# A change to a kernel

A Trainium2 kernel in Tile for eight cores. Each change is traced through the code before it is run; then its result is given, and at the end why.

## The inputs

From the reference program:

~~~python
D_MODEL = 1024
BATCH = 1
SEQ = 512
DEPTH = 2
GLA_HEADS = 4
GLA_DK = D_MODEL // 2 // GLA_HEADS
GLA_DV = D_MODEL // GLA_HEADS
GLA_GATE_RANK = 16
GLA_TAU = 16.0
GLA_CHUNK = 64
NSA_HEADS = 16
NSA_GROUPS = 4
NSA_HPG = NSA_HEADS // NSA_GROUPS
NSA_HEAD_DIM = D_MODEL // NSA_HEADS
CMP_BLOCK = 32
CMP_STRIDE = 16
CMP_HIDDEN = 256
SLC_BLOCK = 64
SLC_TOP_N = 16
WINDOW = 512
Q_BLOCK = 128
ROPE_THETA = 500000.0
ROT_DIM = NSA_HEAD_DIM // 4
N_EXPERTS = 16
N_EXPERT_GROUPS = 4
EXPERTS_PER_GROUP = N_EXPERTS // N_EXPERT_GROUPS
TOP_K = 2
D_FF_EXPERT = D_MODEL // 4
DN_ALPHA = (2 * DEPTH) ** 0.25
DN_BETA = (8 * DEPTH) ** -0.25
LN_EPS = 1e-5
NEG = -1e30
BIG = 1e30
N_GLA_LAYERS = (DEPTH + 1) // 2
N_NSA_LAYERS = DEPTH // 2
GLA_IN = 2 * GLA_HEADS * GLA_DK + 2 * GLA_HEADS * GLA_DV + GLA_GATE_RANK
NSA_IN = NSA_HEADS * NSA_HEAD_DIM + 6 * NSA_GROUPS * NSA_HEAD_DIM + 3 * NSA_HEADS
kernel_name = 'hybrid_gla_nsa_moe_deepnorm'
_drawn_inputs = setup_float32
def setup_float32(seed: int = 0) -> dict:
    key = jax.random.key(0)
    ks = jax.random.split(key, 20)
    f32 = jnp.float32
    def nrm(k, shape, scale):
        return jax.random.normal(k, shape, f32) * scale
    D = D_MODEL
    nG, nN = N_GLA_LAYERS, N_NSA_LAYERS
    cmp_in = CMP_BLOCK * NSA_HEAD_DIM
    return {
        'x': nrm(ks[0], (BATCH, SEQ, D), 1.0),
        'gla_w_in': nrm(ks[1], (nG, D, GLA_IN), D ** -0.5),
        'gla_w_gate_up': nrm(ks[2], (nG, GLA_GATE_RANK, GLA_HEADS * GLA_DK), GLA_GATE_RANK ** -0.5),
        'gla_b_gate': nrm(ks[3], (nG, GLA_HEADS * GLA_DK), 0.1),
        'gla_norm_g': 1.0 + nrm(ks[4], (nG, GLA_DV), 0.02),
        'gla_w_out': nrm(ks[5], (nG, GLA_HEADS * GLA_DV, D), DN_BETA * (GLA_HEADS * GLA_DV) ** -0.5),
        'nsa_w_in': nrm(ks[6], (nN, D, NSA_IN), D ** -0.5),
        'nsa_w_cmp_k1': nrm(ks[7], (nN, cmp_in, CMP_HIDDEN), cmp_in ** -0.5),
        'nsa_w_cmp_k2': nrm(ks[8], (nN, CMP_HIDDEN, NSA_HEAD_DIM), CMP_HIDDEN ** -0.5),
        'nsa_w_cmp_v1': nrm(ks[9], (nN, cmp_in, CMP_HIDDEN), cmp_in ** -0.5),
        'nsa_w_cmp_v2': nrm(ks[10], (nN, CMP_HIDDEN, NSA_HEAD_DIM), CMP_HIDDEN ** -0.5),
        'nsa_cmp_pe': nrm(ks[11], (nN, CMP_BLOCK, NSA_HEAD_DIM), 0.1),
        'nsa_w_out': nrm(ks[12], (nN, NSA_HEADS * NSA_HEAD_DIM, D), DN_BETA * (NSA_HEADS * NSA_HEAD_DIM) ** -0.5),
        'moe_w_router': nrm(ks[13], (D, N_EXPERTS), D ** -0.5),
        'moe_b_router': nrm(ks[14], (N_EXPERTS,), 0.01),
        'moe_w_gate': nrm(ks[15], (DEPTH, N_EXPERTS, D, D_FF_EXPERT), D ** -0.5),
        'moe_w_up': nrm(ks[16], (DEPTH, N_EXPERTS, D, D_FF_EXPERT), D ** -0.5),
        'moe_w_down': nrm(ks[17], (DEPTH, N_EXPERTS, D_FF_EXPERT, D), DN_BETA * D_FF_EXPERT ** -0.5),
        'ln_g': 1.0 + nrm(ks[18], (DEPTH, 2, D), 0.02),
        'ln_b': nrm(ks[19], (DEPTH, 2, D), 0.02),
    }
def setup_float32(seed=0):
    import zlib
    import numpy as np
    out = dict(_drawn_inputs(seed))
    spreads = {}
    factors = {'gla_norm_g': 4.232, 'nsa_cmp_pe': 5.331}
    for name, (base, spread) in spreads.items():
        noise = np.random.default_rng([zlib.crc32(name.encode()), seed]).standard_normal(out[name].shape)
        drawn = base * np.exp(spread * noise) if base else spread * noise
        out[name] = __import__('jax').numpy.asarray(drawn.astype(out[name].dtype))
    for name, factor in factors.items():
        out[name] = (out[name] * factor).astype(out[name].dtype)
    return out
def setup_inputs():
    return {k: jnp.asarray(v).astype(jnp.bfloat16) for k, v in setup_float32(0).items()}
~~~

## The kernel

This version passes the check below.

~~~python
import numpy as np
import ml_dtypes
from concourse import mybir
import concourse.bass as bass
BF = mybir.dt.bfloat16
F32 = mybir.dt.float32
F32R = mybir.dt.float32r
F16 = mybir.dt.float16
AF = mybir.ActivationFunctionType
OP = mybir.AluOpType
AX = mybir.AxisListType
G8 = [list(range(8))]
ALPHA = 4.0 ** 0.25
EPS = 1e-5
ALL = ("core_a", "core_b", "hbm")
def input_shard_spec():
    return {
        "moe_w_gate": (None, ALL, None, None),
        "moe_w_up": (None, ALL, None, None),
        "moe_w_down": (None, ALL, None, None),
        "gla_norm_g": (None, "hbm"),
        "gla_b_gate": (None, ("core_a", "core_b")),
        "gla_w_gate_up": (None, None, ("core_a", "core_b")),
    }
class Pack:
    def __init__(self):
        self.parts, self.off, self.n = [], {}, 0
    def add(self, name, arr):
        a = np.asarray(arr, np.float32)
        p = a.shape[0]
        a = a.reshape(p, -1)
        full = np.zeros((128, a.shape[1]), np.float32)
        full[:p] = a
        self.off[name] = (self.n, a.shape[1])
        self.parts.append(full)
        self.n += a.shape[1]
    def data(self):
        return np.concatenate(self.parts, axis=1)
def build_consts():
    cb, cf = Pack(), Pack()
    i = np.arange(128)
    cb.add("ident", np.eye(128))
    gm = ((i[:, None] // 64 == i[None, :] // 64) & (i[None, :] >= i[:, None])).astype(np.float32)
    cb.add("gmask", gm)
    cb.add("ones", np.ones((128, 128)))
    tri = ((i[:, None] // 64 == i[None, :] // 64) & (i[:, None] < i[None, :])).astype(np.float32)
    cb.add("tri", tri)
    cb.add("maskq", np.where(i[None, :] <= i[:, None], 0.0, -1e30))
    cb.add("maskk", np.where(i[:, None] <= i[None, :], 0.0, -1e30))
    rst = np.ones((128, 512))
    rst[:, ::64] = 0.0
    cb.add("reset", rst)
    cf.add("identf", np.eye(128))
    cf.add("pair", (i[:, None] % 64 == i[None, :] % 64) * 0.5)
    cf.add("iota", np.broadcast_to(np.arange(32.0), (128, 32)))
    e = np.arange(4)
    cf.add("tie", np.broadcast_to((e[None, :] < e[:, None]).astype(np.float32).reshape(1, 16), (128, 16)))
    cf.add("mhalf", np.full((128, 1), -0.5))
    half = 8
    inv = np.power(np.float32(500000.0), -np.arange(half, dtype=np.float32) * np.float32(2.0 / 16)).astype(np.float32)
    pos = (np.arange(4)[None, :] * 128 + i[:, None]).astype(np.float32)
    ang = pos[:, :, None] * inv[None, None, :]
    cf.add("cos", np.cos(ang))
    cf.add("sin", np.sin(ang))
    cpos = (np.arange(31) * 16 + 31).astype(np.float32)
    cang = cpos[:, None] * inv[None, :]
    cf.add("ccos", np.cos(cang))
    cf.add("csin", np.sin(cang))
    q = np.arange(4)[None, :] * 128 + i[:, None]
    cend = np.arange(31) * 16 + 31
    cm = np.where(cend[None, None, :] <= q[:, :, None], 0.0, -1e30)
    cf.add("cmask", cm)
    cf.add("cany", (q >= 31).astype(np.float32))
    return cb, cf
def kernel(tc, ins, outs):
    nc = tc.nc
    out = outs[0]
    cbp, cfp = build_consts()
    cb_d = nc.inline_tensor(cbp.data().astype(ml_dtypes.bfloat16), name="cbdata")
    cf_d = nc.inline_tensor(cfp.data().astype(np.float32), name="cfdata")
    V, S, P, T = nc.vector, nc.scalar, nc.gpsimd, nc.tensor
    from contextlib import ExitStack
    with ExitStack() as es:
        wp = es.enter_context(tc.sbuf_pool(name="wp", bufs=1))
        sp = es.enter_context(tc.sbuf_pool(name="sp", bufs=1))
        wk = es.enter_context(tc.sbuf_pool(name="wk", bufs=2))
        w1 = es.enter_context(tc.sbuf_pool(name="w1", bufs=1))
        pp = es.enter_context(tc.psum_pool(name="pp", bufs=8))
        def ps(shape, dt=F32):
            return pp.tile(shape, dt, name="ps", tag="ps")
        pid = nc.sync.partition_id()
        hd = nc.sync.snap(pid // 2)
        c128 = nc.sync.snap(pid * 128)
        h128 = nc.sync.snap(hd * 128)
        cb = wp.tile([128, cbp.n], BF, name="cb")
        cf = wp.tile([128, cfp.n], F32, name="cf")
        def CB(name, p=128):
            o, n = cbp.off[name]
            return cb[0:p, o:o + n]
        def CF(name, p=128):
            o, n = cfp.off[name]
            return cf[0:p, o:o + n]
        xb = wp.tile([128, 4, 1024], BF, name="xb", tag="xb")
        for i in range(4):
            nc.sync.dma_start(out=xb[:, i, :], in_=ins["x"][0, i * 128:(i + 1) * 128, :])
            if i == 0:
                nc.scalar.dma_start(out=cb[:], in_=cb_d[:, :])
                nc.scalar.dma_start(out=cf[:], in_=cf_d[:, :])
        wi = ins["gla_w_in"]
        def wslice(name, src, n):
            t = wp.tile([128, 8, n], BF, name=name)
            nc.sync.dma_start(out=t[:], in_=src.rearrange("(k p) n -> p k n", p=128))
            return t
        w_gl = wslice("w_gl", wi[0, :, 2048:2064], 16)
        w_gu = wp.tile([17, 128], BF, name="w_gu")
        nc.sync.dma_start(out=w_gu[0:16], in_=ins["gla_w_gate_up"][0])
        nc.sync.dma_start(out=w_gu[16:17], in_=ins["gla_b_gate"][0:1])
        ng = wp.tile([128, 1], BF, name="ng")
        nc.sync.dma_start(out=ng[:], in_=ins["gla_norm_g"][0].unsqueeze(1))
        w_k = wslice("w_k", wi[0, :, bass.ds(h128 + 512, 128)], 128)
        w_q = wslice("w_q", wi[0, :, bass.ds(h128, 128)], 128)
        w_v = wslice("w_v", wi[0, :, bass.ds(c128 + 1024, 128)], 128)
        w_r = wslice("w_r", wi[0, :, bass.ds(c128 + 2064, 128)], 128)
        xres = wp.tile([128, 512], BF, name="xres")
        for h in range(2):
            nc.sync.dma_start(out=xres[h * 64:(h + 1) * 64, :], in_=ins["x"][0, bass.ds(pid * 64, 64), h * 512:(h + 1) * 512])
        lng = wp.tile([128, 4, 512], BF, name="lng")
        lnb = wp.tile([128, 4, 512], BF, name="lnb")
        for h in range(2):
            for t, nm in ((lng, "ln_g"), (lnb, "ln_b")):
                src = ins[nm].rearrange("l s d -> (l s) d")[:, h * 512:(h + 1) * 512]
                nc.sync.dma_start(out=t[h * 64:(h + 1) * 64], in_=src.unsqueeze(0).broadcast_to([64, 4, 512]))
        wrb = wp.tile([128, 8, 16], BF, name="wrb")
        nc.sync.dma_start(out=wrb[:], in_=ins["moe_w_router"][:, :].rearrange("(k p) n -> p k n", p=128))
        brb = wp.tile([128, 16], BF, name="brb")
        nc.sync.dma_start(out=brb[:], in_=ins["moe_b_router"][:].unsqueeze(0).broadcast_to([128, 16]))
        def wload(name, src, n, step=4, tag=None):
            k = src.shape[0] // 128
            t = wp.tile([128, k, n], BF, name=name, tag=tag or name)
            v = src.rearrange("(k p) n -> p k n", p=128)
            for a in range(0, k, step):
                b = min(k, a + step)
                nc.sync.dma_start(out=t[:, a:b], in_=v[:, a:b])
            return t
        gwo = wload("gwo", ins["gla_w_out"][0], 1024, 2)
        moew = []
        def load_moe(l):
            r = []
            for e in range(2):
                r.append((wload("wg%d%d" % (l, e), ins["moe_w_gate"][l, e], 256, 4, "wg%d" % e),
                          wload("wu%d%d" % (l, e), ins["moe_w_up"][l, e], 256, 4, "wu%d" % e),
                          wload("wd%d%d" % (l, e), ins["moe_w_down"][l, e], 1024, 1, "wd%d" % e)))
            moew.append(r)
        load_moe(0)
        nwi = ins["nsa_w_in"]
        w_nk = wp.tile([128, 8, 512], BF, name="w_nk")
        nc.sync.dma_start(out=w_nk[:, :, 0:128], in_=nwi[0, :, bass.ds(c128, 128)].rearrange("(k p) n -> p k n", p=128))
        h64 = nc.sync.snap(hd * 64)
        for b, o in enumerate((0, 1, 2, 4, 3, 5)):
            nc.sync.dma_start(out=w_nk[:, :, 128 + b * 64:192 + b * 64],
                              in_=nwi[0, :, bass.ds(h64 + (1024 + 256 * o), 64)].rearrange("(k p) n -> p k n", p=128))
        w_ng = wslice("w_ng", nwi[0, :, bass.ds(pid * 6 + 2560, 6)], 6)
        w_c1 = wp.tile([128, 32, 256], BF, name="w_c1")
        for a in range(0, 32, 8):
            for j, nm in enumerate(("nsa_w_cmp_k1", "nsa_w_cmp_v1")):
                nc.sync.dma_start(out=w_c1[j * 64:(j + 1) * 64, a:a + 8],
                                  in_=ins[nm][0].rearrange("(t d) n -> d t n", d=64)[:, a:a + 8])
        w_c2 = wp.tile([128, 2, 2, 64], BF, name="w_c2")
        for j, nm in enumerate(("nsa_w_cmp_k2", "nsa_w_cmp_v2")):
            nc.sync.dma_start(out=w_c2[:, j], in_=ins[nm][0].rearrange("(m p) n -> p m n", p=128))
        pe_t = wp.tile([32, 64], BF, name="pe_t")
        nc.sync.dma_start(out=pe_t[:], in_=ins["nsa_cmp_pe"][0])
        nwo = wload("nwo", ins["nsa_w_out"][0], 1024, 2, "gwo")
        load_moe(1)
        ident = CB("ident")
        identh = wp.tile([128, 128], F16, name="identh")
        V.tensor_copy(identh[:], ident)
        wr = wp.tile([128, 8, 16], F32, name="wr")
        V.tensor_copy(wr[:], wrb[:])
        br = wp.tile([128, 16], F32, name="br")
        V.tensor_copy(br[:], brb[:])
        ngf = wp.tile([128, 1], F32, name="ngf")
        V.tensor_copy(ngf[:], ng[:])
        def exchange(dst, src, pat, repeat=False):
            with tc.collective(replica_groups=G8, shared_outs=[dst], sems=1) as cc:
                (r,) = cc.sems
                kw = {"repeat" if repeat else "rearrange": pat}
                n = cc.remote_dma_broadcast_einops(dst, src, remote_sem=r, **kw)
                cc.wait_inc(r, n, acquire=[dst])
        ges = ExitStack()
        gp = ges.enter_context(tc.sbuf_pool(name="gp", bufs=1))
        xT = gp.tile([128, 8, 512], BF, name="xT")
        for i in range(4):
            pt = ps([128, 8, 128], BF)
            for k in range(8):
                T.transpose(pt[:, k], xb[:, i, k * 128:(k + 1) * 128], ident)
            V.tensor_copy(xT[:, 0:4, i * 128:(i + 1) * 128], pt[:, 0:4])
            S.copy(xT[:, 4:8, i * 128:(i + 1) * 128], pt[:, 4:8])
        def proj(w, m):
            p = ps([128, 512])
            for k in range(8):
                T.matmul(p[0:m], w[:, k, :], xT[:, k, :], start=(k == 0), stop=(k == 7))
            return p
        p_gl = proj(w_gl, 16)
        glT = gp.tile([17, 512], BF, name="glT")
        V.memset(glT[:], 1.0)
        V.tensor_copy(glT[0:16], p_gl[0:16])
        p_lg = ps([128, 512])
        T.matmul(p_lg[:], w_gu[:], glT[:], start=True, stop=True)
        def log_sigmoid(dst, src, name):
            ab = gp.tile([128, 512], F32, name=name)
            S.activation(ab[:], src, AF.Abs)
            S.activation(ab[:], ab[:], AF.Exp, scale=-1.0)
            S.activation(ab[:], ab[:], AF.Ln, bias=1.0)
            V.scalar_tensor_tensor(dst, src, 0.0, ab[:], OP.min, OP.subtract)
        mn = gp.tile([128, 512], F32, name="mn")
        log_sigmoid(mn[:], p_lg[:], "ab")
        cum = gp.tile([128, 512], F32, name="cum")
        V.tensor_tensor_scan(cum[:], CB("reset"), mn[:], 0.0, OP.mult, OP.add)
        eb = gp.tile([128, 512], F32, name="eb")
        enb = gp.tile([128, 512], F32, name="enb")
        S.activation(enb[:], cum[:], AF.Exp, scale=-1.0 / 16)
        S.activation(eb[:], cum[:], AF.Exp, scale=1.0 / 16)
        p_k = proj(w_k, 128)
        p_q = proj(w_q, 128)
        kx = gp.tile([128, 512], F32R, name="kx")
        V.tensor_tensor(kx[:], p_k[:], enb[:], OP.mult)
        qd = gp.tile([128, 512], F32R, name="qd")
        V.scalar_tensor_tensor(qd[:], p_q[:], 128.0 ** -0.5, eb[:], OP.mult, OP.mult)
        p_v = ps([128, 4, 128])
        for i in range(4):
            for k in range(8):
                T.matmul(p_v[:, i], xT[:, k, i * 128:(i + 1) * 128], w_v[:, k, :], start=(k == 0), stop=(k == 7))
        vt = gp.tile([128, 4, 128], F32R, name="vt")
        S.copy(vt[:], p_v[:])
        p_r = proj(w_r, 128)
        th = gp.tile([128, 512], F32, name="th")
        log_sigmoid(th[:], p_r[:], "ab2")
        S.activation(th[:], th[:], AF.Exp)
        ur = gp.tile([128, 512], F32, name="ur")
        V.scalar_tensor_tensor(ur[:], p_r[:], ngf[:], th[:], OP.mult, OP.mult)
        p_kt = ps([128, 4, 128])
        for i in range(4):
            T.transpose(p_kt[:, i], kx[:, i * 128:(i + 1) * 128].bitcast(F32), CF("identf"))
        kxt = gp.tile([128, 4, 128], F32R, name="kxt")
        V.tensor_copy(kxt[:], p_kt[:])
        p_a = ps([128, 4, 128])
        for i in range(4):
            T.matmul(p_a[:, i], kx[:, i * 128:(i + 1) * 128], qd[:, i * 128:(i + 1) * 128], start=True, stop=True)
        at = gp.tile([128, 4, 128], F32R, name="at")
        V.tensor_tensor(at[:], p_a[:], CB("gmask").unsqueeze(1).broadcast_to([128, 4, 128]), OP.mult)
        st = gp.tile([128, 7, 128], F32, name="st")
        sb = gp.tile([128, 7, 128], F32R, name="sb")
        p_kv = [ps([128, 4, 128]) for _ in range(2)]
        for n in range(7):
            lo = (n % 2) * 64
            pk = p_kv[n % 2][:, n // 2]
            T.matmul(pk, kxt[lo:lo + 64, n // 2, :], vt[lo:lo + 64, n // 2, :], start=True, stop=True)
            if n == 0:
                V.tensor_copy(st[:, 0], pk)
            else:
                V.scalar_tensor_tensor(st[:, n], st[:, n - 1], eb[:, n * 64 - 1:n * 64], pk, OP.mult, OP.add)
            S.activation(sb[:, n], st[:, n], AF.Copy, scale=eb[:, n * 64 + 63:n * 64 + 64])
        p_o = ps([128, 512])
        for i in range(4):
            T.matmul(p_o[:, i * 128:(i + 1) * 128], vt[:, i], at[:, i], start=True, stop=False, skip_group_check=True)
            for n in (2 * i, 2 * i + 1):
                if n > 0:
                    T.matmul(p_o[:, n * 64:(n + 1) * 64], sb[:, n - 1], qd[:, n * 64:(n + 1) * 64],
                             start=False, stop=True, skip_group_check=True)
        sq = gp.tile([128, 512], BF, name="sq")
        S.activation(sq[:], p_o[:], AF.Square)
        p_ss = ps([128, 512])
        T.matmul(p_ss[:], CB("ones"), sq[:], start=True, stop=True)
        gm = gp.tile([128, 8, 128], F32, name="gm")
        V.tensor_tensor(gm[:, :, 0:64], p_o[:].rearrange("p (s t) -> p s t", s=8),
                        ur[:].rearrange("p (s t) -> p s t", s=8), OP.mult)
        S.copy(gm[:, :, 64:128], p_ss[:].rearrange("p (s t) -> p s t", s=8))
        grx = gp.tile([128, 8, 128], F32, name="grx")
        exchange(grx[:], gm[:], "R p S f -> S p R f")
        g5 = grx[:].rearrange("p (h m) f -> p h m f", m=2)
        ss = gp.tile([128, 4, 64], F32, name="ss")
        V.tensor_tensor(ss[:], g5[:, :, 0, 64:128], g5[:, :, 1, 64:128], OP.add)
        V.tensor_scalar(ss[:], ss[:], 1.0 / 256, EPS, OP.mult, OP.add)
        S.activation(ss[:], ss[:], AF.Ln)
        S.activation(ss[:], ss[:], AF.Exp, scale=-0.5)
        og = gp.tile([128, 8, 64], F16, name="og")
        V.tensor_tensor(og[:].rearrange("p (h m) t -> p h m t", m=2), g5[:, :, :, 0:64],
                        ss[:].unsqueeze(2).broadcast_to([128, 4, 2, 64]), OP.mult)
        def wout(o8, w):
            p = ps([128, 512])
            for s in range(8):
                for h in range(2):
                    T.matmul(p[h * 64:(h + 1) * 64, :], o8[:, s, :], w[:, s, h * 512:(h + 1) * 512],
                             start=(s == 0), stop=(s == 7), skip_group_check=True)
            return p
        def layer_norm(pz, res, idx, name, dt=F32):
            z = sp.tile([128, 512], F32, name="z", tag="z")
            V.scalar_tensor_tensor(z[:], res, ALPHA, pz, OP.mult, OP.add)
            b6 = sp.tile([128, 6], F32, name="b6", tag="b6")
            V.bn_stats(b6[:], z[:])
            mv = sp.tile([128, 2], F32, name="mv", tag="mv")
            V.bn_aggr(mv[:], b6[:])
            V.scalar_tensor_tensor(mv[:, 1:2], mv[:, 0:1], mv[:, 0:1], mv[:, 1:2], OP.mult, OP.add)
            pm = ps([128, 2])
            T.matmul(pm[:], CF("pair"), mv[:], start=True, stop=True)
            mu = sp.tile([128, 4], F32, name="mu", tag="mu")
            V.tensor_copy(mu[:, 0:2], pm[:])
            V.scalar_tensor_tensor(mu[:, 2:3], mu[:, 0:1], mu[:, 0:1], mu[:, 1:2], OP.mult, OP.subtract)
            V.tensor_scalar(mu[:, 2:3], mu[:, 2:3], -1.0, EPS, OP.mult, OP.add)
            P.tensor_tensor(mu[:, 3:4], mu[:, 2:3], CF("mhalf")[:, 0:1], OP.pow)
            y = sp.tile([128, 512], dt, name=name)
            V.tensor_scalar(z[:], z[:], mu[:, 0:1], mu[:, 3:4], OP.subtract, OP.mult)
            V.tensor_tensor(z[:], z[:], lng[:, idx, :], OP.mult)
            V.tensor_tensor(y[:], z[:], lnb[:, idx, :], OP.add)
            return y
        def moe(l, x1):
            xh = sp.tile([128, 512], F16, name="xh", tag="xh")
            S.copy(xh[:], x1[:])
            pt = ps([128, 4, 128])
            for j in range(4):
                T.transpose(pt[:, j], x1[:, j * 128:(j + 1) * 128], CF("identf"))
            xt4 = sp.tile([128, 4, 2, 2, 64], F32, name="xt4", tag="xt4")
            pv = pt[:].rearrange("p j (h t) -> p j h t", h=2)
            V.tensor_copy(xt4[:, :, :, 0, :], pv)
            S.copy(xt4[:, :, :, 1, :], pv)
            pl = ps([128, 16])
            for k in range(8):
                T.matmul(pl[:], xt4[:, k % 4, k // 4].rearrange("p a t -> p (a t)"), wr[:, k, :], start=(k == 0), stop=(k == 7))
            def small(name, shape, dt=F32):
                return sp.tile(shape, dt, name=name, tag=name)
            s = small("r_s", [128, 4, 4])
            sf = s[:].rearrange("p g e -> p (g e)")
            S.activation(sf, pl[:], AF.Exp, scale=-1.0)
            V.tensor_scalar(sf, sf, 1.0, None, OP.add)
            V.reciprocal(sf, sf)
            bi = small("r_bi", [128, 4, 4])
            V.tensor_tensor(bi[:], s[:], br[:].rearrange("p (g e) -> p g e", g=4), OP.add)
            b4 = bi[:].rearrange("p g (a b) -> p g a b", a=2)
            sm = small("r_sm", [128, 4, 2])
            mx = small("r_mx", [128, 4, 2])
            V.tensor_tensor(sm[:], b4[:, :, :, 0], b4[:, :, :, 1], OP.add)
            V.tensor_tensor(mx[:], b4[:, :, :, 0], b4[:, :, :, 1], OP.max)
            gs = small("r_gs", [128, 4])
            V.tensor_tensor(gs[:], mx[:, :, 0], mx[:, :, 1], OP.add)
            V.tensor_tensor(sm[:, :, 0], sm[:, :, 0], sm[:, :, 1], OP.max)
            V.tensor_tensor(gs[:], gs[:], sm[:, :, 0], OP.max)
            gx = small("r_gx", [128, 1])
            V.tensor_reduce(gx[:], gs[:], AX.X, OP.max)
            eq = small("r_eq", [128, 4])
            V.tensor_scalar(eq[:], gs[:], gx[:], None, OP.is_equal)
            cs = small("r_cs", [128, 4])
            V.tensor_tensor_scan(cs[:], eq[:], eq[:], 0.0, OP.bypass, OP.add) if False else V.tensor_tensor_scan(cs[:], CB("ones")[:, 0:4], eq[:], 0.0, OP.mult, OP.add)
            oh = small("r_oh", [128, 4])
            V.scalar_tensor_tensor(oh[:], cs[:], 1.0, eq[:], OP.is_equal, OP.mult)
            ohb = small("r_ohb", [128, 4], BF)
            V.tensor_copy(ohb[:], oh[:])
            pr = ps([128, 4])
            T.matmul(pr[:], CB("tri"), ohb[:], start=True, stop=True)
            tmp = small("r_t", [128, 4, 4])
            s4 = small("r_s4", [128, 4])
            i4 = small("r_i4", [128, 4])
            ohx = oh[:].unsqueeze(2).broadcast_to([128, 4, 4])
            V.tensor_tensor(tmp[:], s[:], ohx, OP.mult)
            V.tensor_reduce(s4[:], tmp[:].rearrange("p g e -> p e g"), AX.X, OP.add)
            V.tensor_tensor(tmp[:], bi[:], ohx, OP.mult)
            V.tensor_reduce(i4[:], tmp[:].rearrange("p g e -> p e g"), AX.X, OP.add)
            ci = i4[:].unsqueeze(2).broadcast_to([128, 4, 4])
            cj = i4[:].unsqueeze(1).broadcast_to([128, 4, 4])
            gt = small("r_gt", [128, 4, 4])
            V.tensor_tensor(gt[:], cj, ci, OP.is_gt)
            V.tensor_tensor(tmp[:], cj, ci, OP.is_equal)
            V.tensor_tensor(tmp[:], tmp[:], CF("tie").rearrange("p (a b) -> p a b", a=4), OP.mult)
            V.tensor_tensor(gt[:], gt[:], tmp[:], OP.add)
            rk = small("r_rk", [128, 4])
            V.tensor_reduce(rk[:], gt[:], AX.X, OP.add)
            w4 = small("r_w4", [128, 4])
            V.scalar_tensor_tensor(w4[:], rk[:], 1.5, s4[:], OP.is_lt, OP.mult)
            ws = small("r_ws", [128, 1])
            V.tensor_reduce(ws[:], w4[:], AX.X, OP.add)
            V.reciprocal(ws[:], ws[:])
            V.tensor_scalar(w4[:], w4[:], ws[:], 0.5, OP.mult, OP.mult)
            rks = small("r_rks", [128, 4])
            V.tensor_scalar(rks[:], oh[:], -1000.0, 1000.0, OP.mult, OP.add)
            V.tensor_tensor(rks[:], rks[:], pr[:], OP.add)
            pf = [ps([128, 512]) for _ in range(2)] if False else None
            rxs = []
            for rd in range(2):
                if rd:
                    V.tensor_scalar(rks[:], rks[:], -32.0, None, OP.add)
                Pm = wk.tile([128, 4, 32], F16, name="Pm", tag="Pm")
                V.tensor_tensor(Pm[:], CF("iota").unsqueeze(1).broadcast_to([128, 4, 32]),
                                rks[:].unsqueeze(2).broadcast_to([128, 4, 32]), OP.is_equal)
                pw = w1.tile([64, 4, 128], BF, name="pw", tag="pw")
                V.tensor_tensor(pw[:], Pm[0:64].rearrange("p g r -> p (g r)").unsqueeze(1).broadcast_to([64, 4, 128]),
                                w4[0:64].unsqueeze(2).broadcast_to([64, 4, 128]), OP.mult)
                msg = w1.tile([128, 8, 320], F16, name="msg", tag="msg")
                m5 = msg[:].rearrange("p (g m) f -> p g m f", m=2)
                for h in range(2):
                    px = ps([128, 4, 128])
                    for j in range(4):
                        T.matmul(px[:, j], xh[h * 64:(h + 1) * 64, j * 128:(j + 1) * 128],
                                 Pm[h * 64:(h + 1) * 64].rearrange("p g r -> p (g r)"), start=True, stop=True)
                    srcv = px[:].rearrange("p j (g r) -> p g j r", g=4)
                    for m in range(2):
                        dst = m5[:, :, m, h * 128:(h + 1) * 128].rearrange("p g (j r) -> p g j r", j=4)
                        if m == 0:
                            V.tensor_copy(dst, srcv)
                        else:
                            S.copy(dst, srcv)
                pg = ps([128, 4, 128])
                T.matmul(pg[:].rearrange("p e c -> p (e c)"), CB("ones", 64), pw[:].rearrange("p e c -> p (e c)"), start=True, stop=True)
                pgv = pg[:].rearrange("p (m e) (g r) -> p m g e r", m=2, g=4)
                for m in range(2):
                    S.copy(m5[:, :, m, 256:320].rearrange("p g (e r) -> p g e r", e=2), pgv[:, m])
                rx = w1.tile([128, 8, 320], F16, name="rx", tag="rx")
                exchange(rx[:], msg[:], "R p S f -> S p R f")
                pu = ps([128, 2, 64], BF)
                P2 = w1.tile([64, 2, 128], BF, name="P2", tag="P2")
                for u in range(2):
                    V.tensor_copy(P2[:, u].rearrange("p (g m r) -> p g m r", g=4, m=2),
                                  Pm[0:64, :, u * 16:(u + 1) * 16].unsqueeze(2).broadcast_to([64, 4, 2, 16]))
                    T.transpose(pu[:, u], P2[:, u], ident[0:64, 0:64])
                un = wk.tile([128, 2, 64], BF, name="un", tag="un")
                V.tensor_copy(un[:], pu[:])
                hT = w1.tile([128, 4, 2, 8, 16], BF, name="hT", tag="hT")
                for e in range(2):
                    wg, wu, wd = moew[l][e]
                    for f in range(2):
                        pgu = ps([128, 2, 256])
                        for gi, w in enumerate((wg, wu)):
                            for k in range(8):
                                T.matmul(pgu[:, gi], w[:, k, f * 128:(f + 1) * 128], rx[:, :, k * 32:(k + 1) * 32],
                                         start=(k == 0), stop=(k == 7))
                        tt = wk.tile([128, 256], F32, name="tt", tag="tt")
                        S.activation(tt[:], pgu[:, 0], AF.Tanh, scale=0.5)
                        t1 = wk.tile([128, 256], BF, name="t1", tag="t1")
                        V.scalar_tensor_tensor(t1[:], tt[:], 1.0, pgu[:, 0], OP.add, OP.mult)
                        t2 = wk.tile([128, 8, 32], BF, name="t2", tag="t2")
                        V.tensor_tensor(t2[:], pgu[:, 1].rearrange("p (s r) -> p s r", s=8),
                                        rx[:, :, 256 + e * 32:288 + e * 32], OP.mult)
                        V.tensor_tensor(hT[:, e * 2 + f].rearrange("p u s r -> p s u r"), t1[:].rearrange("p (s u r) -> p s u r", s=8, u=2),
                                        t2[:].rearrange("p s (u r) -> p s u r", u=2), OP.mult)
                ys = w1.tile([128, 2, 1024], BF, name="ys", tag="ys")
                for u in range(2):
                    for n in range(2):
                        py = ps([128, 512])
                        for ef in range(4):
                            wd = moew[l][ef // 2][2]
                            T.matmul(py[:], hT[:, ef, u].rearrange("p s r -> p (s r)"), wd[:, ef % 2, n * 512:(n + 1) * 512],
                                     start=(ef == 0), stop=(ef == 3))
                        (V.tensor_copy if n else S.copy)(ys[:, u, n * 512:(n + 1) * 512], py[:])
                ry = wk.tile([128, 2, 1024], BF, name="ry", tag="ry")
                exchange(ry[:], ys[:], "R (S a) u f -> S (R a) u f")
                rxs.append((un, ry))
            pz = ps([128, 512])
            for rd, (un, ry) in enumerate(rxs):
                for u in range(2):
                    for h in range(2):
                        T.matmul(pz[h * 64:(h + 1) * 64, :], un[:, u], ry[:, u, h * 512:(h + 1) * 512],
                                 start=(rd == 0 and u == 0), stop=(rd == 1 and u == 1), skip_group_check=True)
            return pz
        pw_o = wout(og, gwo)
        ges.close()
        x1 = layer_norm(pw_o[:], xres[:], 0, "x1")
        x2 = layer_norm(moe(0, x1)[:], x1[:], 1, "x2")
        nes = ExitStack()
        npl = nes.enter_context(tc.sbuf_pool(name="npl", bufs=1, reuse_waits="tile"))
        x2b = npl.tile([128, 512], F16, name="x2b")
        S.copy(x2b[:], x2[:])
        pt = ps([128, 4, 128], F16)
        for j in range(4):
            T.transpose(pt[:, j], x2b[:, j * 128:(j + 1) * 128], identh[:])
        am = npl.tile([128, 8, 64], F16, name="am")
        V.tensor_copy(am[:].rearrange("p (h j) t -> p h j t", h=2), pt[:].rearrange("p j (h t) -> p h j t", h=2))
        xa = npl.tile([128, 8, 8, 64], F16, name="xa")
        exchange(xa[:].rearrange("p s k t -> p s (k t)"), am[:].rearrange("p k t -> p (k t)"), "R p f -> S p R f", repeat=True)
        qkv = npl.tile([128, 4, 512], BF, name="qkv")
        ro = npl.tile([128, 4, 6, 16], F32, name="ro")
        pgt = ps([128, 4, 8])
        p_p = []
        for i in range(4):
            p = ps([128, 512])
            for k in range(8):
                for a in range(2):
                    T.matmul(p[a * 64:(a + 1) * 64], xa[:, 2 * i + a, k, :], w_nk[:, k, :], start=(k == 0), stop=(k == 7), skip_group_check=True)
            for k in range(8):
                for a in range(2):
                    T.matmul(pgt[a * 64:(a + 1) * 64, i, 0:6], xa[:, 2 * i + a, k, :], w_ng[:, k, :], start=(k == 0), stop=(k == 7), skip_group_check=True)
            S.activation(qkv[:, i, 0:128], p[:, 0:128], AF.Copy, scale=0.125)
            S.copy(qkv[:, i, 128:512], p[:, 128:512])
            V.tensor_scalar(ro[:, i, 0:2], p[:, 0:128].rearrange("p (b d) -> p b d", b=2)[:, :, 0:16], 0.125, None, OP.mult)
            V.tensor_copy(ro[:, i, 4:6], p[:, 256:384].rearrange("p (b d) -> p b d", b=2)[:, :, 0:16])
        V.tensor_copy(ro[:, :, 2:4], ro[:, :, 4:6])
        def rope(dst, src, cos, sin, shape, tag):
            ta = wk.tile(shape, F32, name="ra" + tag, tag="ra" + tag)
            tb = wk.tile(shape, F32, name="rb" + tag, tag="rb" + tag)
            V.tensor_tensor(ta[:], src[0], cos, OP.mult)
            V.tensor_tensor(tb[:], src[1], sin, OP.mult)
            V.tensor_tensor(dst[0], ta[:], tb[:], OP.subtract)
            V.tensor_tensor(ta[:], src[1], cos, OP.mult)
            V.tensor_tensor(tb[:], src[0], sin, OP.mult)
            V.tensor_tensor(dst[1], ta[:], tb[:], OP.add)
        cosb = CF("cos").rearrange("p (i d) -> p i d", i=4).unsqueeze(2).broadcast_to([128, 4, 4, 8])
        sinb = CF("sin").rearrange("p (i d) -> p i d", i=4).unsqueeze(2).broadcast_to([128, 4, 4, 8])
        rt = npl.tile([128, 4, 4, 16], BF, name="rt")
        rope((rt[:, :, :, 0:8], rt[:, :, :, 8:16]), (ro[:, :, 0:4, 0:8], ro[:, :, 0:4, 8:16]), cosb, sinb, [128, 4, 4, 8], "m")
        q8 = qkv[:].rearrange("p i (b d) -> p i b d", b=8)
        for i in range(4):
            V.tensor_copy(q8[:, i, 0:2, 0:16], rt[:, i, 0:2])
            V.tensor_copy(q8[:, i, 4:6, 0:16], rt[:, i, 2:4])
        gt = npl.tile([128, 4, 6], F32, name="gt")
        S.activation(gt[:], pgt[:, :, 0:6], AF.Exp, scale=-1.0)
        V.tensor_scalar(gt[:], gt[:], 1.0, None, OP.add)
        V.reciprocal(gt[:], gt[:])
        qa = [npl.tile([66, 512], BF, name="qa%d" % h) for h in range(2)]
        ka = [npl.tile([66, 512], BF, name="ka%d" % b) for b in range(2)]
        for b in range(2):
            V.memset(ka[b][64:66, :], float(b))
            V.memset(ka[b][64:65, :], float(1 - b))
        cT = npl.tile([128, 512], BF, name="cT")
        pts = ps([128, 4, 128], BF)
        for i in range(4):
            T.transpose(pts[:, i], qkv[:, i, 128:256], ident)
        V.tensor_copy(cT[:], pts[:].rearrange("p i t -> p (i t)"))
        for dst, c0 in ((qa[0], 0), (qa[1], 64), (ka[0], 256), (ka[1], 320)):
            pts = ps([128, 4, 128], BF)
            for i in range(4):
                T.transpose(pts[0:64, i], qkv[:, i, c0:c0 + 64], ident)
            V.tensor_copy(dst[0:64, :], pts[0:64].rearrange("p i t -> p (i t)"))
        peT = npl.tile([128, 32], BF, name="peT")
        ppe = ps([64, 32], BF)
        T.transpose(ppe[:], pe_t[:], ident[0:32, 0:32])
        V.tensor_copy(peT[0:64, :], ppe[:])
        V.tensor_copy(peT[64:128, :], ppe[:])
        hc = npl.tile([128, 2, 2, 31], BF, name="hc")
        for j in range(2):
            ph = ps([128, 2, 32])
            for m in range(2):
                for t in range(32):
                    T.matmul(ph[:, m, 0:31], w_c1[j * 64:(j + 1) * 64, t, m * 128:(m + 1) * 128],
                             cT[j * 64:(j + 1) * 64, bass.ds(t, 31, 16)] if False else cT[j * 64:(j + 1) * 64, t:t + 481:16],
                             start=(t == 0), stop=(t == 31))
            pb = ps([128, 2])
            for m in range(2):
                for t in range(32):
                    T.matmul(pb[:, m:m + 1], w_c1[j * 64:(j + 1) * 64, t, m * 128:(m + 1) * 128],
                             peT[j * 64:(j + 1) * 64, t:t + 1], start=(t == 0), stop=(t == 31))
            cbias = wk.tile([128, 2], F32, name="cbias", tag="cbias")
            V.tensor_copy(cbias[:], pb[:])
            for m in range(2):
                hs = wk.tile([128, 31], F32, name="hs", tag="hs")
                V.tensor_scalar(hs[:], ph[:, m, 0:31], cbias[:, m:m + 1], None, OP.add)
                t3 = wk.tile([128, 31], F32, name="t3", tag="t3")
                S.activation(t3[:], hs[:], AF.Tanh, scale=0.5)
                V.scalar_tensor_tensor(t3[:], t3[:], 1.0, hs[:], OP.add, OP.mult)
                V.tensor_scalar(hc[:, j, m], t3[:], 0.5, None, OP.mult)
        pc = ps([31, 2, 64])
        for j in range(2):
            for m in range(2):
                T.matmul(pc[:, j], hc[:, j, m], w_c2[:, j, m], start=(m == 0), stop=(m == 1))
        kcf = npl.tile([31, 16], F32, name="kcf")
        V.tensor_copy(kcf[:], pc[:, 0, 0:16])
        kcm = npl.tile([31, 64], BF, name="kcm")
        V.tensor_copy(kcm[:], pc[:, 0])
        rope((kcm[:, 0:8], kcm[:, 8:16]), (kcf[:, 0:8], kcf[:, 8:16]), CF("ccos", 31), CF("csin", 31), [31, 8], "c")
        vcm = npl.tile([64, 64], BF, name="vcmp")
        V.memset(vcm[:], 0.0)
        V.tensor_copy(vcm[0:31], pc[:, 1])
        V.tensor_copy(vcm[32:63], pc[:, 1])
        pkc = ps([64, 31], BF)
        T.transpose(pkc[:], kcm[:], ident[0:31, 0:31])
        kcT = npl.tile([64, 31], BF, name="kcT")
        V.tensor_copy(kcT[:], pkc[:])
        vv = npl.tile([128, 4, 2, 65], BF, name="vv")
        V.memset(vv[:, :, :, 64:65], 1.0)
        V.tensor_copy(vv[:, :, :, 0:64], qkv[:, :, 384:512].rearrange("p i (b d) -> p i b d", b=2))
        mx = npl.tile([128, 4, 2, 2], BF, name="mxs")
        for i in range(4):
            for h in range(2):
                for b in range(2):
                    n = (i + 1) * 128
                    p = ps([128, 512])
                    T.matmul(p[:, 0:n], qa[h][0:64, i * 128:(i + 1) * 128], ka[b][0:64, 0:n], start=True, stop=False)
                    T.matmul(p[:, n - 128:n], ident, CB("maskq"), start=False, stop=True)
                    V.tensor_reduce(mx[:, i, h, b:b + 1], p[:, 0:n], AX.X, OP.max, negate=True)
        for h in range(2):
            pm = ps([66, 4, 128], BF)
            for i in range(4):
                T.transpose(pm[64:66, i], mx[:, i, h, :], ident)
            V.tensor_copy(qa[h][64:66, :], pm[64:66].rearrange("p i t -> p (i t)"))
        ob = npl.tile([128, 4, 2, 2, 65], F32, name="ob")
        pT = {}
        for h in range(2):
            for b in range(2):
                for j in range(4):
                    n = 512 - j * 128
                    p = ps([128, 512])
                    T.matmul(p[:, 0:n], ka[b][:, j * 128:(j + 1) * 128], qa[h][:, j * 128:512], start=True, stop=False)
                    T.matmul(p[:, 0:128], ident, CB("maskk"), start=False, stop=True)
                    t = npl.tile([128, n], BF, name="pT%d%d%d" % (h, b, j))
                    S.activation(t[:], p[:, 0:n], AF.Exp)
                    pT[h, b, j] = t
                po = ps([128, 4, 65])
                for i in range(4):
                    for j in range(i + 1):
                        T.matmul(po[:, i], pT[h, b, j][:, (i - j) * 128:(i - j + 1) * 128], vv[:, j, b, :],
                                 start=(j == 0), stop=(j == i))
                V.tensor_copy(ob[:, :, h, b, :], po[:])
        pcs = ps([128, 4, 2, 32])
        for i in range(4):
            for h in range(2):
                T.matmul(pcs[:, i, h, 0:31], qa[h][0:64, i * 128:(i + 1) * 128], kcT[:], start=True, stop=True)
        sc = npl.tile([128, 4, 2, 32], F32, name="sc")
        V.tensor_tensor(sc[:, :, :, 0:31], pcs[:, :, :, 0:31],
                        CF("cmask").rearrange("p (i c) -> p i c", i=4).unsqueeze(2).broadcast_to([128, 4, 2, 31]), OP.add)
        cmx = npl.tile([128, 4, 2], F32, name="cmx")
        V.tensor_reduce(cmx[:], sc[:, :, :, 0:31], AX.X, OP.max)
        V.tensor_tensor(sc[:, :, :, 0:31], sc[:, :, :, 0:31], cmx[:].unsqueeze(3).broadcast_to([128, 4, 2, 31]), OP.subtract)
        pcm = npl.tile([128, 4, 2, 32], BF, name="pcm")
        V.memset(pcm[:], 0.0)
        S.activation(pcm[:, :, :, 0:31], sc[:, :, :, 0:31], AF.Exp)
        csum = npl.tile([128, 4, 2], F32, name="csum")
        V.tensor_reduce(csum[:], pcm[:], AX.X, OP.add)
        pct = ps([64, 4, 128], BF)
        for i in range(4):
            T.transpose(pct[:, i], pcm[:, i].rearrange("p h c -> p (h c)"), ident)
        pcT = npl.tile([64, 4, 128], BF, name="pcT")
        V.tensor_copy(pcT[:], pct[:])
        poc = [ps([128, 4, 64]) for _ in range(2)]
        for h in range(2):
            for i in range(4):
                T.matmul(poc[h][:, i], pcT[h * 32:h * 32 + 31, i], vcm[h * 32:h * 32 + 31, :], start=True, stop=True)
        gv = gt[:].rearrange("p i (h b) -> p i h b", h=2)
        co = npl.tile([128, 4, 2, 3], F32, name="co")
        V.reciprocal(csum[:], csum[:])
        V.tensor_tensor(co[:, :, :, 0], gv[:, :, :, 0], csum[:], OP.mult)
        V.tensor_tensor(co[:, :, :, 0], co[:, :, :, 0], CF("cany").unsqueeze(2).broadcast_to([128, 4, 2]), OP.mult)
        rs = npl.tile([128, 4, 2, 2], F32, name="rs")
        V.reciprocal(rs[:], ob[:, :, :, :, 64])
        V.tensor_tensor(co[:, :, :, 1:3], gv[:, :, :, 1:3], rs[:], OP.mult)
        oc = npl.tile([128, 4, 2, 64], F32, name="oc")
        for h in range(2):
            V.tensor_tensor(oc[:, :, h], poc[h][:], co[:, :, h, 0:1].broadcast_to([128, 4, 64]), OP.mult)
        for b in range(2):
            V.tensor_tensor(ob[:, :, :, b, 0:64], ob[:, :, :, b, 0:64], co[:, :, :, 1 + b:2 + b].broadcast_to([128, 4, 2, 64]), OP.mult)
        V.tensor_tensor(oc[:], oc[:], ob[:, :, :, 0, 0:64], OP.add)
        on = npl.tile([128, 4, 128], BF, name="on")
        V.tensor_tensor(on[:].rearrange("p i (h d) -> p i h d", h=2), oc[:], ob[:, :, :, 1, 0:64], OP.add)
        pot = ps([128, 4, 128], BF)
        for i in range(4):
            T.transpose(pot[:, i], on[:, i], ident)
        om = npl.tile([128, 8, 64], BF, name="om")
        V.tensor_copy(om[:].rearrange("p s t -> p (s t)"), pot[:].rearrange("p i t -> p (i t)"))
        orx = npl.tile([128, 8, 64], BF, name="orx")
        exchange(orx[:], om[:], "R p S f -> S p R f")
        pw_n = wout(orx, nwo)
        nes.close()
        x3 = layer_norm(pw_n[:], x2[:], 2, "x3")
        x4 = layer_norm(moe(1, x3)[:], x3[:], 3, "x4", BF)
        xo = wp.tile([128, 8, 512], BF, name="xo", tag="xb")
        exchange(xo[:], x4[:], "R p f -> S p R f", repeat=True)
        for h in range(2):
            nc.sync.dma_start(out=out[0, :, h * 512:(h + 1) * 512].rearrange("(s t) d -> t s d", s=8), in_=xo[h * 64:(h + 1) * 64])
~~~

## The check

Each version is built for the chip and then run in the instruction-level simulator with its race detector on. The run must end, and the outputs must be finite and agree with the reference within bounds. A version can fail by a data race, a semaphore race, a deadlock, NaN or inf, wrong values, a read of memory that it has not written, or a refusal by the build. The simulator fills memory that was never written with NaN and refuses most reads of bytes that still belong to an earlier tile. Tile gives a tile its slot at its first write; tiles of one tag take their slots in the order in which the code first writes them, while other ready work may be reordered; a deadlock over slots is found when the kernel is built.

## Change 1, to the kernel above

~~~diff
--- before.py
+++ after.py
@@ -383,9 +383,13 @@
             rks = small("r_rks", [128, 4])
             V.tensor_scalar(rks[:], oh[:], -1000.0, 1000.0, OP.mult, OP.add)
             V.tensor_tensor(rks[:], rks[:], pr[:], OP.add)
-            pf = [ps([128, 512]) for _ in range(2)] if False else None
-            rxs = []
-            for rd in range(2):
+            own = small("r_own", [128, 4])
+            V.tensor_tensor(own[:], oh[:], pr[:], OP.mult)
+            ovf = small("r_ovf", [128, 1])
+            V.tensor_reduce(ovf[:], own[:], AX.X, OP.add)
+            ovb = small("r_ovb", [128, 1], BF)
+            V.tensor_scalar(ovb[:], ovf[:], 31.5, None, OP.is_gt)
+            def round_(rd):
                 if rd:
                     V.tensor_scalar(rks[:], rks[:], -32.0, None, OP.add)
                 Pm = wk.tile([128, 4, 32], F16, name="Pm", tag="Pm")
@@ -394,7 +398,7 @@
                 pw = w1.tile([64, 4, 128], BF, name="pw", tag="pw")
                 V.tensor_tensor(pw[:], Pm[0:64].rearrange("p g r -> p (g r)").unsqueeze(1).broadcast_to([64, 4, 128]),
                                 w4[0:64].unsqueeze(2).broadcast_to([64, 4, 128]), OP.mult)
-                msg = w1.tile([128, 8, 320], F16, name="msg", tag="msg")
+                msg = w1.tile([128, 8, 322], F16, name="msg", tag="msg")
                 m5 = msg[:].rearrange("p (g m) f -> p g m f", m=2)
                 for h in range(2):
                     px = ps([128, 4, 128])
@@ -413,8 +417,18 @@
                 pgv = pg[:].rearrange("p (m e) (g r) -> p m g e r", m=2, g=4)
                 for m in range(2):
                     S.copy(m5[:, :, m, 256:320].rearrange("p g (e r) -> p g e r", e=2), pgv[:, m])
-                rx = w1.tile([128, 8, 320], F16, name="rx", tag="rx")
+                if rd == 0:
+                    po = ps([128, 1])
+                    T.matmul(po[:], CB("ones", 64), ovb[0:64], start=True, stop=True)
+                    V.tensor_copy(msg[:, :, 320:322], po[:].unsqueeze(1).broadcast_to([128, 8, 2]))
+                rx = w1.tile([128, 8, 322], F16, name="rx", tag="rx")
                 exchange(rx[:], msg[:], "R p S f -> S p R f")
+                if rd == 0:
+                    fl = small("r_fl", [1, 1])
+                    V.tensor_reduce(fl[:], rx[0:1, :, 320:321].rearrange("p s o -> p o s"), AX.X, OP.add)
+                    fi = small("r_fi", [1, 1], mybir.dt.int32)
+                    V.tensor_copy(fi[:], fl[:])
+                    flag.append(fi)
                 pu = ps([128, 2, 64], BF)
                 P2 = w1.tile([64, 2, 128], BF, name="P2", tag="P2")
                 for u in range(2):
@@ -452,13 +466,18 @@
                         (V.tensor_copy if n else S.copy)(ys[:, u, n * 512:(n + 1) * 512], py[:])
                 ry = wk.tile([128, 2, 1024], BF, name="ry", tag="ry")
                 exchange(ry[:], ys[:], "R (S a) u f -> S (R a) u f")
-                rxs.append((un, ry))
-            pz = ps([128, 512])
-            for rd, (un, ry) in enumerate(rxs):
+                pz = ps([128, 512])
                 for u in range(2):
                     for h in range(2):
                         T.matmul(pz[h * 64:(h + 1) * 64, :], un[:, u], ry[:, u, h * 512:(h + 1) * 512],
-                                 start=(rd == 0 and u == 0), stop=(rd == 1 and u == 1), skip_group_check=True)
+                                 start=(u == 0), stop=(u == 1), skip_group_check=True)
+                return pz
+            flag = []
+            pz = round_(0)
+            fv = nc.values_load(flag[0][0:1, 0:1], min_val=0, max_val=512)
+            with tc.If(fv > 0):
+                pz2 = round_(1)
+                V.scalar_tensor_tensor(x1[:], pz2[:], 1.0 / ALPHA, x1[:], OP.mult, OP.add)
             return pz
         pw_o = wout(og, gwo)
         ges.close()
~~~

### Trace

1. The hunks in order.
 - Hunk 1 drops the dead `pf` line and `rxs`. It adds `r_own` [128,4] F32, `r_ovf` [128,1] F32 and `r_ovb` [128,1] BF in `sp`, and turns the loop body into `round_(rd)`.
 - Hunk 2 widens `msg` from 320 to 322 F16 columns.
 - Hunk 3, for `rd == 0`, adds a PSUM tile `po` [128,1], writes `msg[:, :, 320:322]`, widens `rx`, and makes `r_fl` and int32 `r_fi`.
 - Hunk 4 gives each round its own `pz` with flags on `u`, loads the flag into `fv`, and puts round 1 with its two exchanges under `tc.If(fv > 0)`, folding its result into `x1`.

2. Overflow test. `pr` is `tri` transposed times `ohb`, with tri[k,m] = 1 for k < m inside one 64 block, so pr[m,g] counts earlier tokens of group g. `own = oh * pr` leaves the token's own rank and the reduce over 4 groups yields it. Rank 0 gives 0, rank 31 gives 31, rank 32 gives 32 > 31.5. Round 0 matches `iota` 0..31 against `rks`, where the chosen group holds its rank and the others sit at 1000 or more. The flag is therefore raised exactly when round 0 leaves a token out. Both PSUM operand uses have one PSUM input only, and VectorE writes SBUF.

3. Flag matmul. `CB("ones", 64)` is [64,128] bf16 and `ovb[0:64]` is [64,1] bf16, written by `tensor_scalar` under that name. The product is [128,1], the count 0..64 on every partition. Rows 64 to 127 repeat the same 64 tokens, because `xt4` copies each token into both halves, so counting the first 64 is right. `po[:].unsqueeze(1).broadcast_to([128, 8, 2])` goes from [128,1,1] to [128,8,2], and 64 is exact in F16. PSUM is read by VectorE, which is legal. The next `ps` tile has its own bank.

4. Do the eight cores agree? Each source writes its count into all eight destination slots. The pattern "R p S f -> S p R f" gives rx[p, R, f] = msg_R[p, S, f], so partition 0 of `rx` holds eight counts, the same eight on every core. The reduce of [1,1,8] gives [1,1], at most 8 × 64 = 512, which fits `max_val=512`. The int32 copy is exact below 2^24. No core can enter the collective alone.

5. Who writes `fi` before `values_load`? `V.tensor_copy(fi[:], fl[:])`, on a tile whose accesses are tracked. `flag = []` is bound before `round_(0)` is called, so the closure name resolves.

6. Round 1's message. In the second trip `msg` is a new tile, same tag, one slot. Columns 0:256 are written by the h and m copies and 256:320 by the `pgv` copies, but the write of 320:322 stands under `if rd == 0`. `exchange(rx[:], msg[:], ...)` sends all 322. If the branch executes, four bytes per row of an earlier tile are read: a G fault, so the question becomes whether the branch runs.

7. Likelihood of the branch. A core must have 33 or more of its 64 tokens in one group. `x` is random normal, the router columns are drawn with scale `D ** -0.5`, and the column norms differ by about 2 percent. The four groups have near equal odds: mean 16, deviation sqrt(64 × 0.25 × 0.75) = 3.46. A count of 33 lies 4.9 deviations out, about 1e-5 per group and core; with 32 such pairs and two layers the total stays below 0.001. Correlation between tokens could raise it. The first attention output is multiplied per token by `ur` and by its own q, so it does not point all tokens one way. In layer 1 the scaled `nsa_cmp_pe` gives compressed values a common part, but after gate and `w_out` at half scale it is small against `ALPHA` × x, roughly a few hundredths to a tenth of a logit. Even at p = 0.3 the count 33 is 3.8 deviations away. The branch is probably skipped in both layers, and the fault of step 6 stays dormant.

8. Result with the branch skipped. Before, `pz` accumulated over `rd` 0 and 1 with start at (0,0) and stop at (1,1). Round 1 with no token left has `Pm` zero, so `un` is zero and adds nothing. Now start is at u = 0 and stop at u = 1, two matmuls per half, halves h in different quadrants. The Trainium skill's PSUM page says `first_mm` clears the bank only over the quadrants written, so the halves do not disturb each other. `pz` alone is the full sum.

9. Result with the branch taken. `x1 + pz2/ALPHA`, then `ALPHA * x1 + pz` in `layer_norm`, equals the old sum. The xh copy and transposes precede the update and round 1 reads `xh`, not `x1`. The arithmetic holds.

10. PSUM slots. `pz` stays live across the If. Round 1 makes px twice, pg, pu, four pgu, four py and pz2: 13 tiles. With a strict ring of 8 the eighth allocation after `pz` would want its slot, and `pz` is released only by the layer norm after the If. Slots are taken from a free pool instead, so 7 banks serve those short-lived tiles. Each is consumed by an instruction inside the same body, so no cycle forms.

11. Other pools. `un` and `ry` have two slots in `wk`; round 0's are read by its own `pz` matmuls before the If, so no holding remains. `msg`, `rx` and `ys` have one slot each, as they had for the second trip of the old loop.

12. Semaphores across a skipped body. The body's two exchanges signal and wait with `remote_sem=r` and `cc.wait_inc(r, n)`. Taken or skipped uniformly, both the increments and the wait go together, since both belong to the If body. Whether the builder allows a collective in a conditional, or keeps its counts by a cumulative value, is not in the printed lines; that remains a risk, not a finding.

13. Space. `msg` and `rx` grow by 32 bytes each and a handful of tiny tiles are added. A rough sum of the live pools (98 KB in `wp`, 16 in `sp`, 16 in `wk`, 18 in `w1`, 54 in `gp`) is near 202 KB, against about 213 KB usable by the SBUF page of the Trainium skill. More than 5 KiB is left.

14. Weighing. The one concrete defect is the unwritten pair of columns in round 1, met only where a shard puts 33 tokens in one group, which these inputs make very improbable. The riskiest new access is the conditional exchange, closed for agreement by the flag being broadcast into all eight slots of `msg`. The remaining doubt is the builder's treatment of a collective inside the If. The forecast is a pass, with moderate confidence.

Verdict before the run: it passes the check (chance of passing: 60 in 100).

### Result

The version deadlocked.

~~~text
concourse.bass_interp.DeadlockException: Deadlock detected!
Tile wg10_200 (needed by I-201, InstDMACopy from kernel.py::143) is waiting for a slot of tag 'wg0' of pool 'wp' (bufs=1); all of that tag's slots are held by wg00_153.
Tile wu10_203 (needed by I-204, InstDMACopy from kernel.py::143) is waiting for a slot of tag 'wu0' of pool 'wp' (bufs=1); all of that tag's slots are held by wu00_156.
Tile wd10_206 (needed by I-207, InstDMACopy from kernel.py::143) is waiting for a slot of tag 'wd0' of pool 'wp' (bufs=1); all of that tag's slots are held by wd00_159.
Tile wg11_209 (needed by I-210, InstDMACopy from kernel.py::143) is waiting for a slot of tag 'wg1' of pool 'wp' (bufs=1); all of that tag's slots are held by wg01_162.
Tile wu11_212 (needed by I-213, InstDMACopy from kernel.py::143) is waiting for a slot of tag 'wu1' of pool 'wp' (bufs=1); all of that tag's slots are held by wu01_165.
Tile wd11_215 (needed by I-216, InstDMACopy from kernel.py::143) is waiting for a slot of tag 'wd1' of pool 'wp' (bufs=1); all of that tag's slots are held by wd01_168.
Tile ps_752 (needed by I-745, BassTileConditionalBlock from kernel.py::478) is waiting for a slot of tag 'ps' (without tag= or offset=, a tile's tag is its name) of pool 'pp' (bufs=8); only 1 of that tag's slots is held (by ps_726), but this control-flow block can't start until as many are free as its body uses.
If the tiles on a line above must be live at the same time, raise bufs= for their tag or give some of them another tag.
Core 0, ins I-917, InstTensorScalarPtr from kernel.py::299 deadlocked waiting for instruction I-915, InstTensorScalarPtr from kernel.py::480 to complete in instruction I-917
Core 0, ins I-919, InstBNStats from kernel.py::301 deadlocked waiting for instruction I-917, InstTensorScalarPtr from kernel.py::299 to complete in instruction I-919
[cut]
~~~

## Trying a fix

The block at `kernel.py::478`, the `If`, waits for slots of tag `ps` in `pp` (bufs=8) with only `ps_726` held: a block starts only when as many slots are free as its body uses. `round_(1)` writes 13 `ps` tiles, so it likely counts all 8. `ps_726` is the `pz` of `round_(0)`; hunk 4 keeps it in PSUM until `layer_norm`, after the `If`, which closes the circle. The `wg10` to `wd11` lines follow: the body still reads the layer 0 weights. I-917 in `layer_norm` waits for I-915 at line 480, inside the body. The log is cut. No `ps` slot may outlive round 0, so one cure is that `pz` leaves PSUM first; an SBUF copy keeps `layer_norm` unchanged. Separately, round 1 sends `msg[:, :, 320:322]` unwritten, step 6's fault; a memset fills it.

~~~diff
--- before.py
+++ after.py
@@ -418,4 +418,6 @@
                 for m in range(2):
                     S.copy(m5[:, :, m, 256:320].rearrange("p g (e r) -> p g e r", e=2), pgv[:, m])
+                if rd:
+                    V.memset(msg[:, :, 320:322], 0.0)
                 if rd == 0:
                     po = ps([128, 1])
@@ -474,5 +476,6 @@
                 return pz
             flag = []
-            pz = round_(0)
+            pz = small("r_pz", [128, 512])
+            V.tensor_copy(pz[:], round_(0)[:])
             fv = nc.values_load(flag[0][0:1, 0:1], min_val=0, max_val=512)
             with tc.If(fv > 0):
~~~

The copy is the last reader of round 0's `ps` tile, so all 8 slots are free before the block, and the layer 0 weights are released after it. `r_pz` costs 2 KiB per partition in `sp`, on a total near 200 of about 208 KiB. `layer_norm` then reads SBUF, with the same values. The doubt left is how the conditional exchanges and the loaded flag fare once the build gets past the slots; that outweighs the space risk. Chance of passing: 69 in 100.

The patched version passed the check.

The run confirms that with `r_pz` copied out before the `If` the build finds its slots and the check passes; nothing was run on a chip. The patch cures the fault and keeps the conditional round. It gives up 2 KiB per partition and adds one VectorE copy. Raising `bufs` was not open, since `pp` already takes the 8 PSUM banks. The `memset` was not run alone, and the run does not show whether the branch executed.

## Why change 1 failed

The rule that decides the case is about entry. A conditional block is scheduled as one unit, and it starts only when each tag of which the body uses no tile written before it, like `ps` here, has as many free slots as its body uses, at most `bufs`. That 13 short-lived tiles could pass through 7 slots in straight-line code does not help.

The rule comes from the message, except its cap at `bufs`. That cap, and with it a need of all eight slots, is inferred: seven free slots were refused, and the patched version, whose body writes the same 13 `ps` tiles, built with eight.

Before the change `pz` was first written after both rounds, and no conditional block stood between its write and its reader. Any wait of a `ps` tile was then for readers that could run first.

The second fault, the unwritten columns of step 6, was shown by no run. Its rule is that every byte an exchange sends must be written in the tile it is sent from, in each trip.

On a chip. The build stops while the instructions are being ordered, so no program exists and nothing reaches a chip.

The trace in hindsight. Step 10 went wrong. It named the right tile, "`pz` stays live across the If", and counted 13 body tiles correctly, then closed with "7 banks serve those short-lived tiles", assuming that the body takes slots one by one as straight-line code does. With `bufs=8`, a live `pz` and 13 body tiles in print, that was reason to ask whether the block needs its slots at entry. The entry rule comes from the message, except its cap at `bufs`. Step 14 inherits the error: the unwritten columns were not the one concrete defect.

Step 11 is fine, in the failing version and in the patched version alike: round 0's `un` and `ry` are read before the `If`.

Step 6's fault is real in the code but was too lightly left as dormant. The patched version fills `msg[:, :, 320:322]` in round 1, so a pass no longer rests on step 7's estimate for that fault.

Step 12's doubt about collectives in a conditional is answered for the build, and for whatever path ran, by the patched version, which keeps both exchanges in the arm. Its picture of the wait was off: by default `cc.wait_inc` executes nothing, in an arm too. Later accesses of `rx` and `ry` wait for the count, and the join pads the count of a skipped arm.

To carry over. When code is moved into a `tc.If`, count, for each tag of which the body uses no tile written before it, the slots that the whole body uses, at most `bufs`, and compare that with `bufs` less the slots held by tiles written before the block and read after it: the block starts only when the body's need is free at once. A PSUM result carried across such a block can close a cycle; the straight-line kernel never held `pz` across round 1, so its pass was no evidence here.
